# Two-block sequence mixer: local attention, gated recurrence, grouped and memory attention

A Trainium2 kernel in raw Bass, and a series of changes to it. Each change is traced through the code, then its result is given.

The kernel walks phases of weight strips: SP loads each strip into one of two `raw` buffers, the activation engine makes its high part, the pool engine its low part, and PE accumulates three matmuls per 128-row tile. Hooks attached to the strips interleave attention units (scores, turn, values), the transposes of value tiles, the gated recurrence and the split of results into high and low parts. Each engine runs the same strip and hook order through `run`, with a first step, a hardware loop and a tail. Ordering between engines comes from counting semaphores, whose targets inside the phases are mostly computed by `Phase.number` and `Phase.half`; scratch such as `rt`, `pt_sb` and `y_tmp` is single, while `raw`, `w_hi`, `w_lo` and `vt2` alternate by parity.

## The inputs

The reference program's inputs, by name, type and shape:

~~~text
x: float32 [1, 512, 1024]
c: float32 [1, 1024]
g_pre: float32 [1, 1024]
w_c: float32 [1, 1024, 3072]
b_c: float32 [1, 3072]
w_in: float32 [1, 1024, 8192]
conv_w: float32 [1, 4, 1024]
conv_b: float32 [1, 1024]
w_r_f: float32 [1, 16, 64, 64]
b_r_f: float32 [1, 1024]
w_i_f: float32 [1, 16, 64, 64]
b_i_f: float32 [1, 1024]
lam_f: float32 [1, 1024]
w_r_b: float32 [1, 16, 64, 64]
b_r_b: float32 [1, 1024]
w_i_b: float32 [1, 16, 64, 64]
b_i_b: float32 [1, 1024]
lam_b: float32 [1, 1024]
rpb: float32 [1, 16, 15, 31]
w_pa: float32 [1, 1024, 1024]
w_pb: float32 [1, 1024, 1024]
w_o: float32 [1, 1024, 1024]
g_final: float32 [1024]
mem_2: float32 [1, 256, 1024]
norm_g_2: float32 [2, 1024]
mem_norm_g_2: float32 [2, 1024]
w_mem_kv_2: float32 [2, 1024, 1024]
mem_qn_g_2: float32 [2, 128]
mem_kn_g_2: float32 [2, 128]
w_out_2: float32 [2, 1536, 1024]
w_in_a_2: float32 [1, 1024, 11264]
qn_a_2: float32 [1, 3, 128]
kn_a_2: float32 [1, 3, 128]
w_in_b_2: float32 [1, 1024, 3584]
qn_b_2: float32 [1, 128]
kn_b_2: float32 [1, 128]
~~~

## The kernel

This version passes the check below. Parts that the changes do not touch are left out, as marked.

~~~python
from contextlib import ExitStack
import numpy as np
import concourse.bass as bass
from concourse import mybir
F32 = mybir.dt.float32
F32R = mybir.dt.float32r
ALU = mybir.AluOpType
ACT = mybir.ActivationFunctionType
AX_X = mybir.AxisListType.X
P = 128
SEQ = 512
D = 1024
KT = D // P
GRID_W, ROWS = 64, 8
COLS_PER_TILE = P // ROWS
WIN_C = 16
EPS = 1e-6
MASKED = -1e30
LOWEST = -3e38
RG_C = 8.0
RG_STEPS = 7
SETUP_ABS, SETUP_SILU = 3, 6
N_MEM = 256
HD = 128
MEM_HEADS = 4
MEM_W = MEM_HEADS * HD
A_GROUPS = 3
A_HEADS = 8
B_HEADS = 8
B_KV = 2
BRANCH = D + MEM_W
YT = BRANCH // P
HALF = YT // 2
QK_SCALE = float(HD) ** -0.5
VEC = {}
# ... lines 36 to 41 left out
NVEC = _at
class Phase:
    def __init__(self, n, base, per):
        self.n, self.base, self.per = n, dict(base), per
    def number(self, c, k, i):
        per = self.per.get(c, 0)
        return self.base[c] + k + (i * per if per else 0)
    def half(self, c, k, i):
        per = self.per.get(c, 0)
        return (self.base[c] + k) // 2 + (i * (per // 2) if per else 0)
    def parity(self, c, k):
        return (self.base[c] + k) % 2
    def after(self):
        return {c: b + self.n * self.per.get(c, 0) for c, b in self.base.items()}
class Chain:
    def __init__(self, eng, sem, per):
        self.eng, self.sem, self.per, self.base, self.k = eng, sem, per, 0, 0
    def begin(self, number):
        self.base, self.k = number * self.per, 0
    def step(self, ins):
        ins.then_inc(self.sem, 1)
        self.k += 1
    def link(self, ins):
        self.step(ins)
        self.eng.wait_ge(self.sem, self.base + self.k)
    def end(self):
        assert self.k == self.per, (self.k, self.per)
def need(eng, sem, value):
    if not isinstance(value, int) or value > 0:
        eng.wait_ge(sem, value)
class Strip:
    def __init__(self, kind, w, col, acts, g, b, n=SEQ, par=0, sub=0, k0=0, kn=KT, qk=None, rp=None, sil=None, v=None,
# ... lines 74 to 86 left out
def two_block_kernel(nc, xT, memT, vecs, w_c, w_in, gate_w, rpb, mask1, w_pa, w_pb, w_o, w_mem_kv, w_in_a,
                     w_in_b, w_out, mask_a, rope_a, rope_b, ident_d, out):
    ctx = ExitStack()
    with ctx:
        def sb(name, shape, dt=F32, scope=ctx):
            return scope.enter_context(nc.sbuf_tensor(name, shape, dt))
        def sem(name):
            return ctx.enter_context(nc.semaphore(name))
# ... lines 95 to 160 left out
        xt = sb("xt", [P, SEQ], F32, xg)
        xg.close()
        y_lo = sb("y_lo", [P, YT, SEQ], F32R)
        km = sb("km", [P, 2, MEM_HEADS, N_MEM])
        vm = sb("vm", [P, 2, N_MEM // P, MEM_W])
        rope_cos = sb("rope_cos", [P, SEQ])
        rope_sin = sb("rope_sin", [P, SEQ])
        rt = sb("rt", [P, SEQ])
        ru = sb("ru", [P, SEQ])
        vt2 = [sb(f"vt2_{s}", [P, SEQ]) for s in range(2)]
        b2a = ExitStack()
        q2 = [[sb(f"q2_{s}_{g}", [P, SEQ], F32, b2a) for g in range(A_GROUPS)] for s in range(2)]
        k2 = [sb(f"k2_{g}", [P, SEQ], F32, b2a) for g in range(A_GROUPS)]
        v2 = [sb(f"v2_{g}", [P, 4, P], F32, b2a) for g in range(A_GROUPS)]
        msk_a = sb("msk_a", [P, 4 * SEQ + 2 * P], F32, b2a)
        b2a.close()
        b2m = ExitStack()
        mem_x = sb("mem_x", [P, KT, N_MEM], F32, b2m)
        mem_hi = sb("mem_hi", [P, KT, N_MEM], F32R, b2m)
# ... lines 180 to 187 left out
        def psum(name, n):
            return ctx.enter_context(nc.psum_tensor(name, [P, n], F32))
# ... lines 190 to 208 left out
        qk1_ready, vt_ready, comb_ready = sem("qk1_ready"), sem("vt_ready"), sem("comb_ready")
        scored, masked, maxed, exped, inverted, probs_ready = (sem(x) for x in (
            "scored", "masked", "maxed", "exped", "inverted", "probs_ready"))
        transposed, t_out0, t_out1, o_ready = (sem(x) for x in ("transposed", "t_out0", "t_out1", "o_ready"))
        silu_exp, silu_steps, gate_exp, gate_steps = (sem(x) for x in (
            "silu_exp", "silu_steps", "gate_exp", "gate_steps"))
        xa_ready, conv_steps, conv_ready = sem("xa_ready"), sem("conv_steps"), sem("conv_ready")
        rg_gates, rg_exp, rg_steps, rg_decay, rg_root, rg_ix, h_sum = (sem(x) for x in (
            "rg_gates", "rg_exp", "rg_steps", "rg_decay", "rg_root", "rg_ix", "h_sum"))
        y_ready, y_hi_ready, y_lo_ready = sem("y_ready"), sem("y_hi_ready"), sem("y_lo_ready")
        merge_a, merge_b, x_scaled, x_tile, stored = (sem(x) for x in (
            "merge_a", "merge_b", "x_scaled", "x_tile", "stored"))
        load_begun, softmax_begun = sem("load_begun"), sem("softmax_begun")
        b1_zeroed, acc_zero, x_normed, mem_rstd_kept = (sem(x) for x in (
            "b1_zeroed", "acc_zero", "x_normed", "mem_rstd_kept"))
        def vcol(name, k, n=1):
            at = VEC[name][0] + k
            return vec[:, at:at + n] if isinstance(at, int) else vec[:, bass.ds(at, n)]
        def col_of(t, k):
            return t[:, k:k + 1] if isinstance(k, int) else t[:, bass.ds(k, 1)]
        def tile_of(t, k):
            return t[:, k, :] if isinstance(k, int) else t[:, bass.ds(k, 1), :].rearrange("p a m -> p (a m)")
        def rows(w):
            return w.rearrange("(k p) n -> p k n", p=P)
        H = (h_hi, h_lo)
        counts = dict.fromkeys(("g", "b", "qk", "rp", "sil", "sgm", "u", "mu", "pt0", "pt1", "v", "y", "t", "q1",
                                "x"), 0)
        def tile2(base, s):
            return lambda i: base + (i * 2 + s) * P
        def tile1(base):
            return lambda i: base + i * P
# ... lines 240 to 274 left out
        def step_a():
            ticks, w = [], rows(w_in_a)
            for s in range(2):
# ... lines 278 to 281 left out
                for part in range(3):
                    for grp in range(A_GROUPS):
                        col = tile2((part * A_GROUPS + grp) * D, s)
                        g, n = 10 * s + len(strips), part * A_GROUPS + grp
                        if part < 2:
                            dst = (("qa", s, grp), ("ka", grp))[part]
                            gain = (("gq", grp), ("kn_a", grp))[part]
                            strips.append(Strip("head", w, col, H, g, g, par=dst, sub=gain, qk=6 * s + n,
                                                rp=6 * s + n))
                        else:
                            strips.append(Strip("value", w, col, H, g, g, v=3 * s + grp))
                strips.append(Strip("silu", w, tile2(3 * A_GROUPS * D + MEM_W, s), H, 10 * s + 9, 10 * s + 9, par=s,
                                    sil=s))
                hooks = [[] for _ in strips]
                for lead, name in enumerate(("scores", "turn", "values")):
                    for n, un in enumerate(units):
                        hooks[n + lead].insert(0, (name, un))
                hooks[5].append(("out_y", dict(lag=lag, par=1 - s, y=s - 1, base=0)))
                for grp in range(A_GROUPS):
                    hooks[7 + grp].append(("turn_v2", dict(lag=False, pt0=7 * s + grp, v=3 * s + grp,
                                                           dst=v2[grp])))
                ticks += list(zip(strips, hooks))
            return ticks
        def step_mem_heads(layer, w, q0, gate0):
            ticks, w, pend = [], rows(w), None
            for m in range(MEM_HEADS):
# ... lines 308 to 376 left out
        O_SHIFT = phases["a"].base["y"] - KT
# ... lines 378 to 409 left out
        def run(eng, ph, do_strip, do_hook):
            def step(i, late=True, tail=False, final=False):
                for strip, hooks in ph.ticks:
                    if strip is not None and not tail:
                        do_strip(ph, strip, i, final and strip is ph.ticks[-1][0])
                    for name, what in hooks:
                        lag = what["lag"] if isinstance(what, dict) else what.lag
                        if not (lag and not late) and not (tail and not lag):
                            do_hook(ph, name, what, i)
            step(0, late=False)
            looped = ph.n - 1 if ph.peel_last else ph.n
            if looped > 1:
                with eng.Fori(1, looped) as i:
                    step(i)
            if ph.peel_last:
                step(ph.n - 1, final=ph is phases["b_out"])
            step(ph.n, tail=True)
        def head_dst(ph, st, i):
            what = st.par
            if what[0] == "km":
                return km[:, what[1], i, :] if isinstance(i, int) else \
                    km[:, what[1], bass.ds(i, 1), :].rearrange("p a n -> p (a n)")
            if what[0] == "qa":
                return q2[what[1]][what[2]][:, :]
            if what[0] == "ka":
                return k2[what[1]][:, :]
            if what[0] in ("qm", "qb"):
                return qb2[what[1]][:, :]
            assert what[0] == "kb"
            return kb2[what[1]][:, :]
        def head_gain(st):
            return gq[:, st.sub[1]:st.sub[1] + 1] if st.sub[0] == "gq" else vcol(*st.sub)
        def fold(st):
            return 32 if st.par[0] in ("qa", "ka") else 64
        def y_slot(ph, what, i):
            return what["slot"] + what["base"] if "slot" in what else \
                ph.number("y", what["y"], i) - ph.base["y"] + what["base"]
        def grid(t):
            return t.rearrange("p (t c r) -> p t c r", t=4, r=ROWS)
        SQ = dict(pre=0, x1=8, a=16, mem=24, a_out=32)
        TMP = [s_sb[:, 0:SEQ], s_sb[:, SEQ:2 * SEQ]]
        block = ctx.enter_context(nc.Block())
        @block.sync
        def _(sp):
            sp.dma_start(vec[:, :], vecs).then_inc(const_in, 16)
            sp.dma_start(ident[:, :], ident_d).then_inc(const_in, 16)
            sp.dma_start(x0[:, :, :], rows(xT)).then_inc(x_in, 16)
            for n in range(3):
                sp.dma_start(wc_sb[n][:, :, :], rows(w_c)[:, :, n * D:(n + 1) * D]).then_inc(wc_in[n], 16)
            def load_strip(ph, st, i, final):
                col = st.col(i)
                cols = slice(col, col + P) if isinstance(col, int) else bass.ds(sp.snap(col), P)
                s = ph.parity("g", st.g)
                need(sp, lo_ready, ph.number("g", st.g - 1, i))
                sp.sem_inc(load_begun, 1)
                sp.dma_start(raw[s][:, 0:st.kn, :], st.w[:, st.k0:st.k0 + st.kn, cols]).then_inc(raw_in[s], 16)
            def hook(ph, name, what, i):
                pass
            run(sp, phases["block1"], load_strip, hook)
            run(sp, phases["merge"], load_strip, hook)
            run(sp, phases["x1"], load_strip, hook)
            sp.wait_ge(strip_done, phases["mem0"].base["g"])
            sp.dma_start(mem_x[:, :, :], rows(memT)).then_inc(memx_in, 16)
            sp.dma_start(rope_cos[:, :], rope_a[0]).then_inc(rope_in, 16)
            sp.dma_start(rope_sin[:, :], rope_a[1]).then_inc(rope_in, 16)
            run(sp, phases["mem0"], load_strip, hook)
            run(sp, phases["mem1"], load_strip, hook)
            sp.wait_ge(strip_done, phases["a"].base["g"])
            sp.dma_start(msk_a[:, :], mask_a).then_inc(mask_a_in, 16)
            for name in ("a", "a_mem", "a_out"):
                run(sp, phases[name], load_strip, hook)
            sp.wait_ge(head_ready, phases["b_kv"].base["rp"])
            sp.dma_start(rope_cos[:, :], rope_b[0]).then_inc(rope_in, 16)
            sp.dma_start(rope_sin[:, :], rope_b[1]).then_inc(rope_in, 16)
            for name in ("b_kv", "b0", "b1", "b_mem", "b_out"):
                run(sp, phases[name], load_strip, hook)
            for k in range(KT):
                sp.wait_ge(x_tile, phases["b_out"].base["x"] + k + 1)
                sp.dma_start(out[k * P:(k + 1) * P, :], x2[:, k, :]).then_inc(stored, 16)
            sp.wait_ge(stored, 16 * KT)
        @block.tensor
        def _(pe):
# ... lines 492 to 502 left out
            def sum_head(ph, st, i):
                pe_n = ph.number("qk", st.qk, i)
                need(pe, squared, pe_n + 1)
                pe.matmul(ps_n[:, 0:st.n], ones[:, :], sq[:, 0:st.n], start=True, stop=True).then_inc(summed, 1)
            def strip(ph, st, i, final):
                s, o = ph.parity("g", st.g), ps_out[ph.parity("b", st.b)][:, 0:st.n]
                need(pe, lo_ready, ph.number("g", st.g + 1, i))
                if st.first:
                    free = released(ph, st, i)
                    if free is not None:
                        need(pe, *free)
                hi, lo = st.acts
                for k in range(st.kn):
                    if k == st.kn // 2 and st.prev is not None and st.prev.qk is not None:
                        sum_head(ph, st.prev, i)
                    at = st.k0 + k
                    begin, end = st.first and k == 0, st.last and k == st.kn - 1
                    pe.matmul(o, w_hi[s][:, k, :], lo[:, at, :], start=begin, stop=False, skip_group_check=True)
                    pe.matmul(o, w_lo[s][:, k, :], hi[:, at, :], start=False, stop=False, skip_group_check=True)
                    mm = pe.matmul(o, w_hi[s][:, k, :], hi[:, at, :], start=False, stop=end, skip_group_check=True)
                mm.then_inc(strip_done, 1)
            def scores(ph, un, i):
                need(pe, exped, ph.number("u", un.u, i))
                if un.kind == "n":
# ... lines 527 to 545 left out
                else:
                    need(pe, normed, ph.number("qk", un.ready, i))
                    for t in range(4):
                        mm = pe.matmul(ps_s[:, 256 * t:256 * t + 256], qb2[un.par][:, P * t:P * t + P],
                                       km[:, un.idx, un.u, :], start=True, stop=True)
                mm.then_inc(scored, 1)
            def turn(ph, un, i):
                need(pe, probs_ready, ph.number("u", un.u + 1, i))
                need(pe, t_out0, ph.number("pt0", un.pt0, i))
# ... lines 555 to 557 left out
                tr.then_inc(transposed, 1)
            def values(ph, un, i):
                need(pe, t_out0, ph.number("pt0", un.pt0 + 1, i))
                need(pe, t_out1, ph.number("pt1", un.pt1 + 1, i))
# ... lines 562 to 585 left out
                if un.last:
                    mm.then_inc(o_ready, 1)
            def turn_values(ph, what, i, src, tiles):
                need(pe, vt_ready, ph.number("v", what["v"] + 1, i))
                need(pe, t_out0, ph.number("pt0", what["pt0"], i))
                if tiles > 4:
                    need(pe, t_out1, ph.number("pt1", what["pt1"], i))
                for c in range(tiles):
                    tr = pe.transpose(ps_t[:, P * c:P * c + P], src[:, P * c:P * c + P], ident[:, :])
                tr.then_inc(transposed, 1)
            def hook(ph, name, what, i):
                if name == "scores":
                    scores(ph, what, i)
                elif name == "turn":
                    turn(ph, what, i)
                elif name == "values":
                    values(ph, what, i)
                elif name == "turn_v1":
                    turn_values(ph, what, i, vt1, 5)
                elif name == "turn_v2":
                    turn_values(ph, what, i, vt2[ph.parity("v", what["v"])], 4)
                elif name == "turn_vm":
                    turn_values(ph, what, i, vt2[0], 2)
                elif name == "gates":
                    t, d, par = ph.number("t", what["t"], i), what["d"], what["par"]
                    need(pe, gw_in[par], 32 * ph.half("t", what["t"] + 2, i))
                    need(pe, conv_ready, t + 1)
                    need(pe, rg_exp, 2 * t + d)
                    for n in range(2):
                        mm = pe.matmul(ps_s[:, SEQ * n:SEQ * n + SEQ], gw[par][:, 2 * d + n, :], xc[par][:, :],
                                       start=True, stop=True)
                    mm.then_inc(rg_gates, 1)
            pe.wait_ge(pool_setup, 1)
            feature_sum(0, 8, SEQ)
            pe.wait_ge(const_in, 32)
            pe.wait_ge(b1_zeroed, 1)
            pe.wait_ge(h_lo_ready, 8)
            run(pe, phases["block1"], strip, hook)
# ... lines 624 to 645 left out
        def _(act):
            act.preload_act_table_set("natural_log_exp_and_others")
            def split_weights(g, s, half):
                need(act, raw_in[s], 16 * (half + 1))
                need(act, strip_done, g - 1)
                act.activation(w_hi[s][:, :, :], raw[s][:, :, :], ACT.Copy).then_inc(hi_ready, 1)
            def square(n, src, width):
                need(act, facc, n)
                act.activation(sq[:, 0:width], src, ACT.Square).then_inc(fsquared, 1)
            def feature_rstd(n, width):
                act.wait_ge(fsummed, n + 1)
                act.activation(sq[:, 0:width], ps_n[:, 0:width], ACT.Ln, bias=eps[:, :],
                               scale=1.0 / D).then_inc(flogged, 1)
                act.wait_ge(flogged, n + 1)
                act.activation(sq[:, 0:width], sq[:, 0:width], ACT.Exp, scale=-0.5).then_inc(frstd, 1)
            def split_h(first, dst, width):
                for k in range(KT):
                    act.wait_ge(fnormed, first + k + 1)
                    act.activation(dst[:, k, :], TMP[k % 2][:, 0:width], ACT.Copy).then_inc(h_hi_ready, 1)
            act.wait_ge(const_in, 32)
            act.wait_ge(pool_setup, 1)
            act.activation(setup_e[:, 0:8], vcol("c", 0, 8), ACT.Exp, scale=-1.0).then_inc(setup_act, 1)
# ... lines 668 to 675 left out
            def evacuate(ph, st, i):
                src = ps_out[ph.parity("b", st.b)][:, 0:st.n]
                if st.kind in ("pa", "pb"):
                    return
                if st.kind not in ("x1", "x_add", "x_last"):
                    need(act, strip_done, ph.number("g", st.g + 1, i))
                if st.kind == "q1":
                    act.activation(grid(q1[st.par][:, :])[:, :, ::-1, :], grid(src), ACT.Copy, scale=0.125).then_inc(qk1_ready, 1)
                elif st.kind == "k1":
                    act.activation(k1[st.par][:, 64:64 + SEQ], src, ACT.Copy).then_inc(qk1_ready, 1)
                    load_tile(ph, st, i)
                elif st.kind == "v1":
                    act.activation(vt1[:, 64:64 + SEQ], src, ACT.Copy).then_inc(vt_ready, 1)
                elif st.kind == "value":
                    dst = vt2[0 if st.n < SEQ else ph.parity("v", st.v)]
                    act.activation(dst[:, 0:st.n], src, ACT.Copy).then_inc(vt_ready, 1)
                elif st.kind == "xa":
                    need(act, conv_ready, ph.number("t", st.t, i))
                    act.activation(xa[:, 2:2 + SEQ].rearrange("p (r c) -> p c r", r=ROWS),
                                   src.rearrange("p (c r) -> p c r", r=ROWS), ACT.Copy).then_inc(xa_ready, 1)
                elif st.kind == "silu":
                    need(act, silu_steps, 3 * ph.number("sil", st.sil, i))
                    act.activation(eb[:, :], src, ACT.Exp, scale=-1.0).then_inc(silu_exp, 1)
                elif st.kind == "sigmoid":
                    need(act, gate_steps, 2 * ph.number("sgm", st.sil, i))
                    act.activation(eb[:, :], src, ACT.Exp, scale=-1.0).then_inc(gate_exp, 1)
                elif st.kind == "head":
                    need(act, normed, ph.number("qk", st.qk, i))
                    act.activation(sq[:, 0:st.n], src, ACT.Square).then_inc(squared, 1)
                elif st.kind == "x1":
                    x = ph.number("x", st.x, i)
                    need(act, x_tile, x + 1)
                    load_x(x, st.par, i)
                    square(8 + x, tile_of(x2, x), SEQ)
                elif st.kind == "x_add" and st.last:
                    x = ph.number("x", st.x, i)
                    need(act, x_tile, x + 1)
                    square(SQ["a_out"] - ph.base["x"] + x, tile_of(x2, x - ph.base["x"]), SEQ)
            def load_tile(ph, st, i):
                t, par = ph.number("t", st.par, i), st.par
                need(act, comb_ready, 2 * ph.number("t", st.par - 1, i))
                for r in range(ROWS):
                    src = bass.AP(tensor=rpb.tensor, offset=t * (15 * 2 * 47) + (ROWS - 1 - r) * 2 * 47,
                                  ap=[[1, 16], [47, 2 * ROWS], [1, 32]])
                    act.dma_start(brow[par][r:P:ROWS, :, :], src).then_inc(brow_in[par], 16)
                need(act, rg_gates, 2 * ph.number("t", st.par - 1, i))
                for b in range(2):
                    r = slice(64 * b, 64 * b + 64)
                    at = 2 * t + b
                    src = gate_w[at:at + 1] if isinstance(at, int) else gate_w[bass.ds(at, 1)]
                    act.dma_start(gw[par][r, :, r], src.rearrange("a i g j -> (a i) g j")).then_inc(gw_in[par], 16)
            def load_x(x, par, i):
# ... lines 728 to 732 left out
            def scale_head(ph, st, i):
# ... lines 734 to 738 left out
                act.activation(sq[:, 0:st.n], sq[:, 0:st.n], ACT.Exp, scale=-0.5).then_inc(rstd_ready, 1)
            def strip(ph, st, i, final):
                if not final:
                    split_weights(ph.number("g", st.g + 1, i), ph.parity("g", st.g + 1), ph.half("g", st.g + 1, i))
                if st.prev is not None and st.prev.qk is not None:
                    scale_head(ph, st.prev, i)
                evacuate(ph, st, i)
            def exps(ph, un, i):
# ... lines 747 to 752 left out
                e.then_inc(exped, 1)
            def split_y(ph, y, i, dst):
                n = ph.number("y", y, i)
                need(act, y_ready, n + 1)
                act.activation(dst, y_tmp[:, :], ACT.Copy).then_inc(y_hi_ready, 1)
            def hook(ph, name, what, i):
                if name == "scores":
                    exps(ph, what, i)
                elif name == "turn":
                    need(act, transposed, ph.number("pt0", what.pt0 + 1, i))
                    act.activation(pt_sb[:, 0:512], ps_t[:, 0:512], ACT.Copy).then_inc(t_out0, 1)
                elif name in ("turn_v1", "turn_v2", "turn_vm"):
                    need(act, transposed, ph.number("pt0", what["pt0"] + 1, i))
                    if name == "turn_v1":
                        dst, n = v1[what["par"]][:, 0:4, :], 512
                    elif name == "turn_v2":
                        dst, n = what["dst"][:, :, :], 512
                    else:
                        c = slice(P * i, P * i + P) if isinstance(i, int) else bass.ds(i * P, P)
                        dst, n = vm[:, what["layer"], :, c], 256
                    act.activation(dst, ps_t[:, 0:n].rearrange("p (c d) -> p c d", d=P), ACT.Copy).then_inc(t_out0, 1)
                elif name == "gates":
                    t, d, par = ph.number("t", what["t"], i), what["d"], what["par"]
                    n = 2 * t + d
                    need(act, rg_gates, n + 1)
                    need(act, rg_steps, RG_STEPS * n)
                    need(act, rg_ix, n)
                    for j in range(2):
                        e = act.activation(e_ri[:, j, :], ps_s[:, SEQ * j:SEQ * j + SEQ], ACT.Exp,
                                           bias=col_of(neg_gate_b[:, 2 * d + j, :], t), scale=-1.0)
                    e.then_inc(rg_exp, 1)
                    need(act, rg_steps, RG_STEPS * n + 2)
                    act.activation(a_rg[:, :], e_ri[:, 0, :], ACT.Exp, scale=col_of(decay[:, d, 0, :], t))
                    act.activation(t_rg[:, :], e_ri[:, 0, :], ACT.Tanh,
                                   scale=col_of(decay[:, d, 1, :], t)).then_inc(rg_decay, 1)
                    need(act, rg_steps, RG_STEPS * n + 5)
                    act.activation(t_rg[:, :], t1_rg[:, :], ACT.Sqrt).then_inc(rg_root, 1)
                    act.preload_act_table_set("natural_log_exp_and_others")
                elif name == "out_b":
                    split_y(ph, what["y"], i, tile_of(yb_hi, ph.number("t", what["t"], i)))
                elif name == "out_a":
                    split_y(ph, what["y"], i, tile_of(ya_hi, ph.number("t", what["t"], i)))
                elif name == "out_y":
                    split_y(ph, what["y"], i, tile_of(y_hi, y_slot(ph, what, i)))
            act.wait_ge(b1_zeroed, 1)
            act.dma_start(msk1[:, :, :], mask1).then_inc(mask1_in, 16)
            run(act, phases["block1"], strip, hook)
            def merge_strip(ph, st, i, final):
                strip(ph, st, i, final)
                if st.kind == "pb":
                    split_y(ph, 0, i, tile_of(m_hi, i))
            run(act, phases["merge"], merge_strip, hook)
            act.wait_ge(strip_done, phases["x1"].base["g"])
            for k in range(2):
                act.dma_start(xr[k][:, :], xT[k * P:(k + 1) * P, :]).then_inc(xr_in[k], 16)
            run(act, phases["x1"], strip, hook)
            feature_rstd(1, SEQ)
            act.wait_ge(x_normed, KT)
            for k in range(KT):
                square(16 + k, x2[:, k, :], SEQ)
            feature_rstd(2, SEQ)
            split_h(8, h_hi, SEQ)
            act.wait_ge(memx_in, 16)
            for k in range(KT):
                square(24 + k, mem_x[:, k, :], N_MEM)
            feature_rstd(3, N_MEM)
            split_h(16, mem_hi, N_MEM)
            run(act, phases["mem0"], strip, hook)
            split_h(24, mem_hi, N_MEM)
# ... lines 822 to 828 left out
        def _(pool):
            pool.memset(ones[:, :], 1.0)
            pool.memset(eps[:, :], EPS).then_inc(pool_setup, 1)
            def split_weights(g, s):
                need(pool, hi_ready, g + 1)
                pool.tensor_tensor(w_lo[s][:, :, :], raw[s][:, :, :], w_hi[s][:, :, :].bitcast(F32),
                                   ALU.subtract).then_inc(lo_ready, 1)
            def split_h(first, dst, hi, width):
                for k in range(KT):
                    pool.wait_ge(h_hi_ready, first + k + 1)
                    pool.tensor_tensor(dst[:, k, :], TMP[k % 2][:, 0:width], hi[:, k, :].bitcast(F32),
                                       ALU.subtract).then_inc(h_lo_ready, 1)
# ... lines 841 to 843 left out
            for s in range(2):
                pool.memset(k1[s][:, 0:64], 0.0)
                pool.memset(k1[s][:, 64 + SEQ:], 0.0)
                pool.memset(gw[s][:, :, :], 0.0)
            pool.memset(vt1[:, 0:64], 0.0)
            pool.memset(vt1[:, 64 + SEQ:], 0.0)
            pool.memset(xa[:, 0:2], 0.0)
            pool.memset(xa[:, 2 + SEQ:], 0.0).then_inc(b1_zeroed, 1)
            split_weights(0, 0)
            def strip(ph, st, i, final):
                if not final:
                    split_weights(ph.number("g", st.g + 1, i), ph.parity("g", st.g + 1))
                if st.prev is not None and st.prev.rp is not None:
                    rotate(ph, st.prev, i)
            def rotate(ph, st, i):
                n = ph.number("rp", st.rp, i)
                r = slice(0, 2 * fold(st))
                dst = head_dst(ph, st, i)
                need(pool, head_ready, n)
                need(pool, normed, ph.number("qk", st.qk + 1, i))
                pool.tensor_tensor(rt[r, :], dst[r, :], rope_cos[r, :], ALU.mult).then_inc(crossed, 1)
                need(pool, crossed, n + 1)
                need(pool, turned, n + 1)
                pool.tensor_tensor(dst[r, :], rt[r, :], ru[r, :], ALU.add).then_inc(head_ready, 1)
            def split_y(ph, y, i, dst, hi):
                n = ph.number("y", y, i)
                need(pool, y_hi_ready, n + 1)
                pool.tensor_tensor(dst, y_tmp[:, :], hi.bitcast(F32), ALU.subtract).then_inc(y_lo_ready, 1)
            def hook(ph, name, what, i):
                if name == "scores" and what.kind == "n":
                    t = ph.number("t", what.t, i)
                    need(pool, brow_in[what.par], P * ph.half("t", what.t + 2, i))
                    need(pool, masked, ph.number("mu", what.mu, i))
                    rows_h = brow[what.par][:, :, :].rearrange("p (r h) j -> p h j r", h=2)[:, what.sub]
                    for q in range(4):
                        c = pool.tensor_tensor(comb[:, q, :].rearrange("p (j r) -> p j r", r=ROWS), rows_h,
                                               msk1[:, q, :].rearrange("p (j r) -> p j r", r=ROWS), ALU.add)
                    c.then_inc(comb_ready, 1)
                elif name == "gates":
                    t, d, par = ph.number("t", what["t"], i), what["d"], what["par"]
                    n = 2 * t + d
                    need(pool, rg_steps, RG_STEPS * n + 2)
                    pool.tensor_tensor(ix_rg[:, :], e_ri[:, 1, :], xc[par][:, :], ALU.mult).then_inc(rg_ix, 1)
                elif name == "out_b":
                    at = ph.number("t", what["t"], i)
                    split_y(ph, what["y"], i, tile_of(yb_lo, at), tile_of(yb_hi, at))
                elif name == "out_a":
                    at = ph.number("t", what["t"], i)
                    split_y(ph, what["y"], i, tile_of(ya_lo, at), tile_of(ya_hi, at))
                elif name == "out_y":
                    at = y_slot(ph, what, i)
                    split_y(ph, what["y"], i, tile_of(y_lo, at), tile_of(y_hi, at))
            pool.wait_ge(mask1_in, 16)
            run(pool, phases["block1"], strip, hook)
            def merge_strip(ph, st, i, final):
                strip(ph, st, i, final)
                if st.kind == "pb":
                    split_y(ph, 0, i, tile_of(m_lo, i), tile_of(m_hi, i))
# ... lines 902 to 916 left out
        def _(dve):
# ... lines 918 to 922 left out
            link(dve.memset(acc[:, :], 0.0))
            dve.wait_ge(const_in, 32)
            lam = vcol("lam", 0, 16)
            link(dve.tensor_scalar(lam_t[:, 0, :], lam, -1.0, None, ALU.mult))
# ... lines 927 to 983 left out
            def evacuate(ph, st, i):
                src = ps_out[ph.parity("b", st.b)][:, 0:st.n]
                if st.kind == "silu":
                    n = ph.number("sil", st.sil, i)
                    need(dve, silu_exp, n + 1)
                    silu_chain.begin(n)
                    one_over_one_plus(silu_chain, eb[:, :])
                    silu_chain.step(dve.tensor_tensor(sz[st.par][:, :], src, eb[:, :], ALU.mult))
                    silu_chain.end()
                elif st.kind == "sigmoid":
                    n = ph.number("sgm", st.sil, i)
                    need(dve, gate_exp, n + 1)
                    gate_chain.begin(n)
                    gate_chain.link(dve.tensor_scalar(eb[:, :], eb[:, :], 1.0, None, ALU.add))
                    gate_chain.step(dve.reciprocal(sz[st.par][:, :], eb[:, :]))
                    gate_chain.end()
                elif st.kind == "pa":
                    need(dve, strip_done, ph.number("g", st.g + 1, i))
                    need(dve, gate_steps, 2 * ph.number("sgm", st.sil + 1, i))
                    dve.tensor_tensor(ta[:, :], src, sz[0][:, :], ALU.mult).then_inc(merge_a, 1)
                elif st.kind == "pb":
                    t = ph.number("t", 0, i)
                    need(dve, strip_done, ph.number("g", st.g + 1, i))
                    need(dve, gate_steps, 2 * ph.number("sgm", st.sil + 1, i))
                    dve.tensor_tensor(tb[:, :], src, sz[1][:, :], ALU.mult).then_inc(merge_b, 1)
                    need(dve, merge_a, t + 1)
                    need(dve, merge_b, t + 1)
                    need(dve, y_lo_ready, ph.number("y", 0, i))
                    dve.tensor_tensor(y_tmp[:, :], ta[:, :], tb[:, :], ALU.add).then_inc(y_ready, 1)
                elif st.kind == "x1":
                    x = ph.number("x", st.x, i)
                    need(dve, strip_done, ph.number("g", st.g + 1, i))
                    dve.tensor_scalar(xt[:, :], src, col_of(mod[:, :], 16 + x), None, ALU.mult).then_inc(x_scaled, 1)
                    need(dve, x_scaled, x + 1)
                    need(dve, xr_in[st.par], 16 * (ph.half("x", st.x, i) + 1))
                    grid = "p (c a r) -> p a r c"
                    for a in range(4):
                        ins = dve.tensor_tensor(
                            tile_of(x2, x).rearrange("p (a r c) -> p a r c", a=4, r=ROWS)[:, a],
                            xt[:, :].rearrange(grid, a=4, r=ROWS)[:, a],
                            xr[st.par][:, :].rearrange(grid, a=4, r=ROWS)[:, a], ALU.add)
                    ins.then_inc(x_tile, 1)
                    accumulate(8 + x, SEQ)
                elif st.kind in ("x_add", "x_last") and st.last:
                    x = ph.number("x", st.x, i)
                    need(dve, strip_done, ph.number("g", st.g + 1, i))
                    t = tile_of(x2, x - ph.base["x"])
                    dve.tensor_tensor(t, src, t, ALU.add).then_inc(x_tile, 1)
                    if st.kind == "x_add":
                        accumulate(SQ["a_out"] - ph.base["x"] + x, SEQ)
            def scale_head(ph, st, i):
# ... lines 1035 to 1040 left out
                need(dve, normed, ph.number("qk", st.qk + 1, i))
                need(dve, head_ready, ph.number("rp", st.rp, i))
                f = fold(st)
                dve.tensor_tensor(ru[0:f, :], dst[f:2 * f, :], rope_sin[f:2 * f, :], ALU.mult)
                dve.tensor_tensor(ru[f:2 * f, :], dst[0:f, :], rope_sin[0:f, :], ALU.mult).then_inc(turned, 1)
            def strip(ph, st, i, final):
                if st.prev is not None and st.prev.qk is not None:
                    scale_head(ph, st.prev, i)
                evacuate(ph, st, i)
            def softmax(ph, un, i):
                u = ph.number("u", un.u, i)
                need(dve, scored, u + 1)
                if un.kind == "n":
                    need(dve, comb_ready, u + 1)
                elif un.kind == "a":
                    dve.wait_ge(mask_a_in, 16)
                dve.sem_inc(softmax_begun, 1)
                if un.kind == "n":
                    for t in range(4):
                        r = slice(256 * t, 256 * t + 256)
                        ins = dve.tensor_tensor_reduce(s_sb[:, r], ps_s[:, r], comb[:, t, :], 1.0, LOWEST, ALU.add,
                                                       ALU.max, mx[:, t:t + 1])
                    ins.then_inc(masked, 1)
                    need(dve, masked, ph.number("mu", un.mu + 1, i))
                    dve.tensor_scalar(nmx[:, :], mx[:, :], -1.0, None, ALU.mult).then_inc(maxed, 1)
                elif un.kind == "a":
                    dve.tensor_tensor_reduce(s_sb[:, 0:SEQ], ps_s[:, 0:SEQ], msk_a[:, SEQ * un.sub:SEQ * un.sub + SEQ],
                                             1.0, LOWEST, ALU.add, ALU.max, mx[:, 0:1])
                    dve.tensor_tensor_reduce(s_sb[:, SEQ:SEQ + 256], ps_s[:, SEQ:SEQ + 256], msk_a[:, 4 * SEQ:],
                                             1.0, LOWEST, ALU.add, ALU.max, mx[:, 1:2]).then_inc(masked, 1)
                    need(dve, masked, ph.number("mu", un.mu + 1, i))
                    dve.tensor_reduce(nmx[:, 0:1], mx[:, 0:2], AX_X, ALU.max, negate=True).then_inc(maxed, 1)
                else:
                    w = un.width
                    dve.tensor_reduce(nmx[:, 0:un.groups], ps_s[:, :].rearrange("p (g w) -> p g w", w=w), AX_X,
                                      ALU.max, negate=True).then_inc(maxed, 1)
                need(dve, exped, u + 1)
                dve.reciprocal(rs[:, 0:un.groups], rs[:, 0:un.groups]).then_inc(inverted, 1)
                need(dve, inverted, u + 1)
                for g in range(un.groups):
                    r = slice(un.width * g, un.width * g + un.width)
                    ins = dve.tensor_scalar(p_sb[:, r], p_sb[:, r], rs[:, g:g + 1], None, ALU.mult)
                ins.then_inc(probs_ready, 1)
# ... lines 1084 to 1162 left out
            for k in range(KT):
                dve.scalar_tensor_tensor(x2[:, k, :], x2[:, k, :], vcol("g_final", k), sq[:, :], ALU.mult,
                                         ALU.mult).then_inc(x_normed, 1)
            for k in range(KT):
                accumulate(16 + k, SEQ)
# ... lines 1168 to 1177 left out
            def normalise_mem(layer):
                for k in range(KT):
                    need(dve, h_lo_ready, 16 + 8 * layer + k - 1)
                    dve.scalar_tensor_tensor(TMP[k % 2][:, 0:N_MEM], mem_x[:, k, :],
                                             vcol("mem_norm_g", 8 * layer + k), mem_rstd[:, :], ALU.mult,
                                             ALU.mult).then_inc(fnormed, 1)
            normalise_mem(0)
            run(dve, phases["mem0"], strip, hook)
            dve.wait_ge(strip_done, phases["mem1"].base["g"])
            normalise_mem(1)
            run(dve, phases["mem1"], strip, hook)
            dve.wait_ge(rope_in, 32)
            for name in ("a", "a_mem"):
                run(dve, phases[name], strip, hook)
            dve.memset(acc[:, :], 0.0).then_inc(acc_zero, 1)
            dve.wait_ge(acc_zero, 4)
            run(dve, phases["a_out"], strip, hook)
            normalise(5, 32, x2, vcol("norm_g", 8, 8), SEQ)
            dve.wait_ge(rope_in, 64)
            for name in ("b_kv", "b0", "b1", "b_mem", "b_out"):
                run(dve, phases[name], strip, hook)
# ... lines 1199 to 1224 left out
def kernel(**inputs):
# ... lines 1226 to 1229 left out
    def by_tile(v):
        return np.asarray(v).reshape(-1, P).T
# ... lines 1232 to 1250 left out
    for name in list(arrays):
        arrays[name] = np.ascontiguousarray(arrays[name])
        dt = mybir.dt.from_np(arrays[name].dtype)
        aps[name] = nc.dram_tensor(name + "_dram", arrays[name].shape, dt, kind="ExternalInput").ap()
    aps["out"] = nc.dram_tensor("out_dram", (D, SEQ), F32, kind="ExternalOutput").ap()
# ... lines 1256 to 1260 left out
~~~

## The check

Each version is built for the chip and then run in the instruction-level simulator with its race detector on. The run must end, and the outputs must be finite and agree with the reference within bounds. A version can fail by a data race (a PSUM bank conflict among them), a semaphore race, a deadlock, NaN or inf, wrong values, a read of memory that it has not written, or a refusal by the build. The simulator fills memory that was never written with NaN and refuses most reads of bytes that still belong to an earlier tile.

## Change 1, to the kernel above

~~~diff
--- before.py
+++ after.py
@@ -218,7 +218,6 @@
         y_ready, y_hi_ready, y_lo_ready = sem("y_ready"), sem("y_hi_ready"), sem("y_lo_ready")
         merge_a, merge_b, x_scaled, x_tile, stored = (sem(x) for x in (
             "merge_a", "merge_b", "x_scaled", "x_tile", "stored"))
-        load_begun, softmax_begun = sem("load_begun"), sem("softmax_begun")
         b1_zeroed, acc_zero, x_normed, mem_rstd_kept = (sem(x) for x in (
             "b1_zeroed", "acc_zero", "x_normed", "mem_rstd_kept"))
         def vcol(name, k, n=1):
@@ -293,9 +292,10 @@
                 strips.append(Strip("silu", w, tile2(3 * A_GROUPS * D + MEM_W, s), H, 10 * s + 9, 10 * s + 9, par=s,
                                     sil=s))
                 hooks = [[] for _ in strips]
-                for lead, name in enumerate(("scores", "turn", "values")):
-                    for n, un in enumerate(units):
-                        hooks[n + lead].insert(0, (name, un))
+                for n, un in enumerate(units):
+                    hooks[n].append(("scores", un))
+                    hooks[n + 1].insert(0, ("turn", un))
+                    hooks[n + 2].insert(0, ("values", un))
                 hooks[5].append(("out_y", dict(lag=lag, par=1 - s, y=s - 1, base=0)))
                 for grp in range(A_GROUPS):
                     hooks[7 + grp].append(("turn_v2", dict(lag=False, pt0=7 * s + grp, v=3 * s + grp,
@@ -460,8 +460,9 @@
                 col = st.col(i)
                 cols = slice(col, col + P) if isinstance(col, int) else bass.ds(sp.snap(col), P)
                 s = ph.parity("g", st.g)
+                if not isinstance(i, int):
+                    sp.wait_ge(const_in, 32)
                 need(sp, lo_ready, ph.number("g", st.g - 1, i))
-                sp.sem_inc(load_begun, 1)
                 sp.dma_start(raw[s][:, 0:st.kn, :], st.w[:, st.k0:st.k0 + st.kn, cols]).then_inc(raw_in[s], 16)
             def hook(ph, name, what, i):
                 pass
@@ -1049,12 +1050,12 @@
                 evacuate(ph, st, i)
             def softmax(ph, un, i):
                 u = ph.number("u", un.u, i)
-                need(dve, scored, u + 1)
                 if un.kind == "n":
+                    dve.wait_ge(mask1_in, 16)
                     need(dve, comb_ready, u + 1)
                 elif un.kind == "a":
                     dve.wait_ge(mask_a_in, 16)
-                dve.sem_inc(softmax_begun, 1)
+                need(dve, scored, u + 1)
                 if un.kind == "n":
                     for t in range(4):
                         r = slice(256 * t, 256 * t + 256)
~~~

The change deletes load_begun and softmax_begun, adds a const_in wait to looped loads and a mask1_in wait to softmax, moves the scored wait, and rebuilds step_a's hook lists so turn precedes values. Two things are to be checked: whether values reads each unit's pt_sb before the next unit's turn copy overwrites it, and whether load_strip refills raw[s] only after lo_ready has released it.

Slot k of the hook lists receives unit k-2's values, unit k-1's turn and unit k's scores. The new loop goes unit by unit: unit k-2 inserts its values at 0, then unit k-1 inserts its turn at 0, in front of it. The old loop inserted every values last, so values stood first.

PE now issues turn(k-1) ahead of values(k-2), and `tr.then_inc(transposed, 1)` fires with values(k-2) still queued. The Trainium skill's TensorE page has matmuls complete in program order, so that count vouches only for earlier PE work. The activation engine's copy waits for nothing else: `need(act, transposed, ph.number("pt0", what.pt0 + 1, i))`, then a write of `pt_sb[:, 0:512]`. `pt_sb` has no index, so unit k-1 lands on columns that unit k-2's values has yet to read. Since values also waits for t_out1, a second copy, on lines left out, fills further columns; the only count that the printed turn raises for it is transposed too.

For `raw[s]`, strip g replaces strip g-2. `need(sp, lo_ready, ph.number("g", st.g - 1, i))` asks for g-1 splits, which are strips 0 to g-2, and each split waited for hi_ready. That refill is ordered; the `pt_sb` write is a data race.

Verdict: it fails with a data race.

Result: the version failed with a data race.

~~~text
RaceCondition: Single-core race (core 0)
WRITE(pt_sb) without proper synchronization with prior op READ(pt_sb) which is PE instruction #3463, but this WRITE is only synchronized with PE instructions through #3458.
Prior Instruction I-3125 :  PE Matmult out=[dt.float32@ps_o_set:[[512, 128], [1, 128]]] in=[dt.float32@pt_sb_set+512:[[1024, 128], [1, 128]], dt.float32@v2_1_set:[[512, 128], [1, 128]]] start_tensor_calc=False stop_tensor_calc=False tile_size=(128, 128) tile_position=(0, 0) 
Current Instruction I-10954 : DVE TensorCopy wait:S[transposed]>=37 out=[dt.float32@pt_sb_set+512:[[1024, 128], [1, 256]]] in=[dt.float32@ps_t_set+512:[[1024, 128], [1, 256]]]  update:S[t_out1]++1
~~~

## Change 2, to the kernel above

~~~diff
--- before.py
+++ after.py
@@ -167,7 +167,7 @@
         rope_sin = sb("rope_sin", [P, SEQ])
         rt = sb("rt", [P, SEQ])
         ru = sb("ru", [P, SEQ])
-        vt2 = [sb(f"vt2_{s}", [P, SEQ]) for s in range(2)]
+        vt2 = sb("vt2", [P, SEQ])
         b2a = ExitStack()
         q2 = [[sb(f"q2_{s}_{g}", [P, SEQ], F32, b2a) for g in range(A_GROUPS)] for s in range(2)]
         k2 = [sb(f"k2_{g}", [P, SEQ], F32, b2a) for g in range(A_GROUPS)]
@@ -218,7 +218,6 @@
         y_ready, y_hi_ready, y_lo_ready = sem("y_ready"), sem("y_hi_ready"), sem("y_lo_ready")
         merge_a, merge_b, x_scaled, x_tile, stored = (sem(x) for x in (
             "merge_a", "merge_b", "x_scaled", "x_tile", "stored"))
-        load_begun, softmax_begun = sem("load_begun"), sem("softmax_begun")
         b1_zeroed, acc_zero, x_normed, mem_rstd_kept = (sem(x) for x in (
             "b1_zeroed", "acc_zero", "x_normed", "mem_rstd_kept"))
         def vcol(name, k, n=1):
@@ -293,9 +292,10 @@
                 strips.append(Strip("silu", w, tile2(3 * A_GROUPS * D + MEM_W, s), H, 10 * s + 9, 10 * s + 9, par=s,
                                     sil=s))
                 hooks = [[] for _ in strips]
-                for lead, name in enumerate(("scores", "turn", "values")):
-                    for n, un in enumerate(units):
-                        hooks[n + lead].insert(0, (name, un))
+                for n, un in enumerate(units):
+                    hooks[n].append(("scores", un))
+                    hooks[n + 1].insert(0, ("turn", un))
+                    hooks[n + 2].insert(0, ("values", un))
                 hooks[5].append(("out_y", dict(lag=lag, par=1 - s, y=s - 1, base=0)))
                 for grp in range(A_GROUPS):
                     hooks[7 + grp].append(("turn_v2", dict(lag=False, pt0=7 * s + grp, v=3 * s + grp,
@@ -461,7 +461,8 @@
                 cols = slice(col, col + P) if isinstance(col, int) else bass.ds(sp.snap(col), P)
                 s = ph.parity("g", st.g)
                 need(sp, lo_ready, ph.number("g", st.g - 1, i))
-                sp.sem_inc(load_begun, 1)
+                if not isinstance(i, int):
+                    sp.wait_ge(const_in, 32)
                 sp.dma_start(raw[s][:, 0:st.kn, :], st.w[:, st.k0:st.k0 + st.kn, cols]).then_inc(raw_in[s], 16)
             def hook(ph, name, what, i):
                 pass
@@ -603,9 +604,9 @@
                 elif name == "turn_v1":
                     turn_values(ph, what, i, vt1, 5)
                 elif name == "turn_v2":
-                    turn_values(ph, what, i, vt2[ph.parity("v", what["v"])], 4)
+                    turn_values(ph, what, i, vt2, 4)
                 elif name == "turn_vm":
-                    turn_values(ph, what, i, vt2[0], 2)
+                    turn_values(ph, what, i, vt2, 2)
                 elif name == "gates":
                     t, d, par = ph.number("t", what["t"], i), what["d"], what["par"]
                     need(pe, gw_in[par], 32 * ph.half("t", what["t"] + 2, i))
@@ -687,8 +688,7 @@
                 elif st.kind == "v1":
                     act.activation(vt1[:, 64:64 + SEQ], src, ACT.Copy).then_inc(vt_ready, 1)
                 elif st.kind == "value":
-                    dst = vt2[0 if st.n < SEQ else ph.parity("v", st.v)]
-                    act.activation(dst[:, 0:st.n], src, ACT.Copy).then_inc(vt_ready, 1)
+                    act.activation(vt2[:, 0:st.n], src, ACT.Copy).then_inc(vt_ready, 1)
                 elif st.kind == "xa":
                     need(act, conv_ready, ph.number("t", st.t, i))
                     act.activation(xa[:, 2:2 + SEQ].rearrange("p (r c) -> p c r", r=ROWS),
@@ -1052,10 +1052,7 @@
                 need(dve, scored, u + 1)
                 if un.kind == "n":
                     need(dve, comb_ready, u + 1)
-                elif un.kind == "a":
-                    dve.wait_ge(mask_a_in, 16)
-                dve.sem_inc(softmax_begun, 1)
-                if un.kind == "n":
+                    dve.wait_ge(mask1_in, 16)
                     for t in range(4):
                         r = slice(256 * t, 256 * t + 256)
                         ins = dve.tensor_tensor_reduce(s_sb[:, r], ps_s[:, r], comb[:, t, :], 1.0, LOWEST, ALU.add,
@@ -1064,6 +1061,7 @@
                     need(dve, masked, ph.number("mu", un.mu + 1, i))
                     dve.tensor_scalar(nmx[:, :], mx[:, :], -1.0, None, ALU.mult).then_inc(maxed, 1)
                 elif un.kind == "a":
+                    dve.wait_ge(mask_a_in, 16)
                     dve.tensor_tensor_reduce(s_sb[:, 0:SEQ], ps_s[:, 0:SEQ], msk_a[:, SEQ * un.sub:SEQ * un.sub + SEQ],
                                              1.0, LOWEST, ALU.add, ALU.max, mx[:, 0:1])
                     dve.tensor_tensor_reduce(s_sb[:, SEQ:SEQ + 256], ps_s[:, SEQ:SEQ + 256], msk_a[:, 4 * SEQ:],
~~~

The change makes vt2 one buffer, rebuilds step_a's hook lists so turn precedes values, deletes load_begun and softmax_begun, and adds or moves waits on const_in, mask1_in and mask_a_in. Two things are to be checked: whether values reads each unit's pt_sb before the next turn copy overwrites it, and whether turn_v2 has transposed vt2 before the next value strip's evacuate writes it.

Slot k holds unit k-2's values, unit k-1's turn and unit k's scores. Unit k-1 inserts its turn at 0 after unit k-2 has inserted its values there, so PE raises transposed for unit k-1 before it issues values(k-2). The copy into the single `pt_sb` waits on transposed alone, so it can overwrite unread probabilities. That is a fault, but half 0's unit hooks serve the head before (`y=s - 1`), which the first step does not have.

Phase a's value strips sit in slots 6, 7 and 8 of a half, and `hooks[7 + grp]` holds turn_v2 of group grp. In slot 7 PE therefore runs the second value strip first and transposes the first group's `vt2` after it. The activation engine, in the same slot, waits for strip_done of that second strip and then writes `vt2[:, 0:st.n]`. Its wait on transposed comes only in the later turn_v2 hook.

Strip_done is raised before the transposes are issued, so nothing orders their read ahead of the write. With one buffer, this data race comes already in the first half.

Verdict: it fails with a data race.

Result: the version failed with a data race.

~~~text
RaceCondition: Single-core race (core 0)
WRITE(vt2) without proper synchronization with prior op READ(vt2) which is PE instruction #3307, but this WRITE is only synchronized with PE instructions through #3306.
Prior Instruction I-2940 :  PE Matmult wait:S[t_out0]>=32 out=[dt.float32@ps_t_set:[[1024, 128], [1, 128]]] in=[dt.float32@ident_set:[[128, 128], [1, 128]], dt.float32@vt2_set:[[512, 128], [1, 128]]] start_tensor_calc=True stop_tensor_calc=True is_transpose=True tile_size=(128, 128) tile_position=(0, 0) 
Current Instruction I-7520 : ACT Activation wait:S[strip_done]>=112 out=[dt.float32@vt2_set:[[512, 128], [1, 512]]] in=[dt.float32@ps_out1_set:[[512, 128], [1, 512]], 0, 1, 0] func=ActivationFunctionType.Copy  update:S[vt_ready]++1
~~~

## Change 3, to the kernel above

~~~diff
--- before.py
+++ after.py
@@ -802,6 +802,7 @@
                 if st.kind == "pb":
                     split_y(ph, 0, i, tile_of(m_hi, i))
             run(act, phases["merge"], merge_strip, hook)
+            act.preload_act_table_set("natural_log_exp_and_others")
             act.wait_ge(strip_done, phases["x1"].base["g"])
             for k in range(2):
                 act.dma_start(xr[k][:, :], xT[k * P:(k + 1) * P, :]).then_inc(xr_in[k], 16)
@@ -850,11 +851,12 @@
             pool.memset(xa[:, 0:2], 0.0)
             pool.memset(xa[:, 2 + SEQ:], 0.0).then_inc(b1_zeroed, 1)
             split_weights(0, 0)
+            split_weights(1, 1)
             def strip(ph, st, i, final):
-                if not final:
-                    split_weights(ph.number("g", st.g + 1, i), ph.parity("g", st.g + 1))
                 if st.prev is not None and st.prev.rp is not None:
                     rotate(ph, st.prev, i)
+                if not final:
+                    split_weights(ph.number("g", st.g + 2, i), ph.parity("g", st.g + 2))
             def rotate(ph, st, i):
                 n = ph.number("rp", st.rp, i)
                 r = slice(0, 2 * fold(st))
@@ -879,11 +881,6 @@
                         c = pool.tensor_tensor(comb[:, q, :].rearrange("p (j r) -> p j r", r=ROWS), rows_h,
                                                msk1[:, q, :].rearrange("p (j r) -> p j r", r=ROWS), ALU.add)
                     c.then_inc(comb_ready, 1)
-                elif name == "gates":
-                    t, d, par = ph.number("t", what["t"], i), what["d"], what["par"]
-                    n = 2 * t + d
-                    need(pool, rg_steps, RG_STEPS * n + 2)
-                    pool.tensor_tensor(ix_rg[:, :], e_ri[:, 1, :], xc[par][:, :], ALU.mult).then_inc(rg_ix, 1)
                 elif name == "out_b":
                     at = ph.number("t", what["t"], i)
                     split_y(ph, what["y"], i, tile_of(yb_lo, at), tile_of(yb_hi, at))
~~~

The change adds an activation-table preload, makes the pool engine split weights two strips ahead and after rotate, and removes its gates branch, which wrote ix_rg. Two things are to be checked: whether ix_rg and rg_ix still get the writes and increments that their users need, and whether every hi_ready count split_weights awaits is reached without the activation engine needing a later pool step.

The removed branch wrote `ix_rg` and added one to rg_ix per gates hook. The activation engine keeps `need(act, rg_ix, n)` with n = 2 * t + d. At n = 0 `need` drops the wait; at n = 1 it asks for an increment that the removed line supplied. This is a fault, which the activation engine reaches at the second gates hook.

In slot g the activation engine opens with the split of strip g + 1, which brings hi_ready to g + 2. Count g + 3 comes at the start of slot g + 1, after all its hooks of slot g. The pool engine now splits strip g + 2 in slot g, so it awaits g + 3 before its own hooks of slot g.

Take the slot whose scores hook carries the first "n" unit, u = 0. The pool's comb write is behind its hi_ready wait. On the vector engine softmax stands at `need(dve, comb_ready, u + 1)`, needing 1, with maxed not yet raised. The activation engine's exps in that hook needs this unit's maximum, so slot g + 1 never starts and hi_ready stays at g + 2. The circle closes on the first unit: deadlock.

Verdict: it deadlocks.

Result: the version deadlocked.

~~~text
DeadlockException: Deadlock detected!
simulate(): machine quiescent with 19 timeline(s) still parked — deadlock:
  core 0 I-1335: parked on SemWait { wait: SyncWait { sync_type: semaphore, id: 150, ant_name: Some("probs_ready"), wait_mode: sem_ge_imm, wait_value: Some(1), wait_reg: None }, receive_overhead_ns: 12 }
  core 0 I-6554: parked on DeviceAcquire { device: Engine { engine: Activation, component: WAIT_STAGE }, role: OTHER, parts: DeviceParts { mask: 65535, mode: 0 } }
  core 0 I-6554: parked on SemWait { wait: SyncWait { sync_type: semaphore, id: 147, ant_name: Some("maxed"), wait_mode: sem_ge_imm, wait_value: Some(1), wait_reg: None }, receive_overhead_ns: 8 }
  core 0 I-6555: parked on DeviceAcquire { device: Engine { engine: Activation, component: WAIT_STAGE }, role: OTHER, parts: DeviceParts { mask: 65535, mode: 0 } }
[cut]
~~~

## Change 4, to the kernel above

~~~diff
--- before.py
+++ after.py
@@ -218,7 +218,6 @@
         y_ready, y_hi_ready, y_lo_ready = sem("y_ready"), sem("y_hi_ready"), sem("y_lo_ready")
         merge_a, merge_b, x_scaled, x_tile, stored = (sem(x) for x in (
             "merge_a", "merge_b", "x_scaled", "x_tile", "stored"))
-        load_begun, softmax_begun = sem("load_begun"), sem("softmax_begun")
         b1_zeroed, acc_zero, x_normed, mem_rstd_kept = (sem(x) for x in (
             "b1_zeroed", "acc_zero", "x_normed", "mem_rstd_kept"))
         def vcol(name, k, n=1):
@@ -460,8 +459,9 @@
                 col = st.col(i)
                 cols = slice(col, col + P) if isinstance(col, int) else bass.ds(sp.snap(col), P)
                 s = ph.parity("g", st.g)
+                if not isinstance(i, int):
+                    sp.wait_ge(const_in, 32)
                 need(sp, lo_ready, ph.number("g", st.g - 1, i))
-                sp.sem_inc(load_begun, 1)
                 sp.dma_start(raw[s][:, 0:st.kn, :], st.w[:, st.k0:st.k0 + st.kn, cols]).then_inc(raw_in[s], 16)
             def hook(ph, name, what, i):
                 pass
@@ -1052,10 +1052,6 @@
                 need(dve, scored, u + 1)
                 if un.kind == "n":
                     need(dve, comb_ready, u + 1)
-                elif un.kind == "a":
-                    dve.wait_ge(mask_a_in, 16)
-                dve.sem_inc(softmax_begun, 1)
-                if un.kind == "n":
                     for t in range(4):
                         r = slice(256 * t, 256 * t + 256)
                         ins = dve.tensor_tensor_reduce(s_sb[:, r], ps_s[:, r], comb[:, t, :], 1.0, LOWEST, ALU.add,
@@ -1186,6 +1182,7 @@
             dve.wait_ge(strip_done, phases["mem1"].base["g"])
             normalise_mem(1)
             run(dve, phases["mem1"], strip, hook)
+            dve.wait_ge(mask_a_in, 16)
             dve.wait_ge(rope_in, 32)
             for name in ("a", "a_mem"):
                 run(dve, phases[name], strip, hook)
~~~

The change deletes load_begun and softmax_begun, adds a const_in wait to looped loads, and replaces softmax's mask_a_in wait with one wait before phase a on the vector engine. Two things are to be checked: whether mask_a_in reaches 16 without any vector step behind that wait and before msk_a is read, and whether load_strip refills raw[s] only after lo_ready has released it.

The load `sp.dma_start(msk_a[:, :], mask_a).then_inc(mask_a_in, 16)` brings the semaphore to 16 and stands behind `sp.wait_ge(strip_done, phases["a"].base["g"])`. That count consists of strips through mem1. The vector engine's new wait follows `run(dve, phases["mem1"], strip, hook)`, so its steps for those strips are already ahead of it. What it holds back is phase a, whose weights SP loads behind the same strip_done wait, so the mask load needs none of it. The "a" branch of softmax reads `msk_a` on the vector engine itself, inside the runs issued after the wait; 16 is the full count of one DMA, so the bytes have landed.

Strip g goes to `raw[s]` by parity and replaces strip g-2. The kept line `need(sp, lo_ready, ph.number("g", st.g - 1, i))` asks for g-1, the low splits of strips 0 to g-2. Each low split waited for hi_ready of its strip, so both reads of `raw[s]` are over. The added const_in wait asks for 32, which the `vec` and `ident` loads give at 16 each, so looped loads proceed.

Verdict: it passes the check.

Result: the version passed the check.
